# A change to a kernel

A Trainium2 kernel in raw Bass. Each change is traced through the code before it is run; then its result is given, and at the end why.

## The inputs

From the reference program:

~~~python
D_MODEL = 1024
BATCH = 1
SEQ = 2048
DEPTH = 1
D_LRU = D_MODEL // 2
D_CM = D_MODEL - D_LRU
D_MIX = D_LRU + D_CM
LRU_HEADS = 8
LRU_HEAD_DIM = D_LRU // LRU_HEADS
CM_GROUPS = 8
CONV_SHORT = 4
CONV_LONG = 31
LRU_C = 8.0
D_FF = ((8 * D_MODEL + 3 * 256 - 1) // (3 * 256)) * 256
D_IN = 2 * D_LRU + 2 * D_CM
EPS = 1e-6
kernel_name = "hymba_style_rglru_conformer_hybrid"
_drawn_inputs = setup_inputs
def setup_inputs(seed: int = 0) -> dict:
    key = jax.random.key(seed)
    ks = jax.random.split(key, 24)
    f32 = jnp.float32
    def nrm(k, shape, fan_in, scale=1.0):
        return jax.random.normal(k, shape, f32) * (scale * fan_in ** -0.5)
    def gain(k, shape):
        return 1.0 + 0.05 * jax.random.normal(k, shape, f32)
    def bias(k, shape):
        return 0.02 * jax.random.normal(k, shape, f32)
    u = jax.random.uniform(ks[9], (DEPTH, D_LRU), f32, 0.9, 0.999)
    a0 = u ** (1.0 / LRU_C)
    lru_lambda = jnp.log(a0) - jnp.log1p(-a0)
    return {
        "x": jax.random.normal(ks[0], (BATCH, SEQ, D_MODEL), f32),
        "norm_mix": gain(ks[1], (DEPTH, D_MODEL)),
        "w_in": nrm(ks[2], (DEPTH, D_MODEL, D_IN), D_MODEL),
        "conv4_w": nrm(ks[3], (DEPTH, CONV_SHORT, D_LRU), CONV_SHORT),
        "conv4_b": bias(ks[4], (DEPTH, D_LRU)),
        "gate_a_w": nrm(ks[5], (DEPTH, LRU_HEADS, LRU_HEAD_DIM, LRU_HEAD_DIM), LRU_HEAD_DIM),
        "gate_a_b": bias(ks[6], (DEPTH, D_LRU)),
        "gate_x_w": nrm(ks[7], (DEPTH, LRU_HEADS, LRU_HEAD_DIM, LRU_HEAD_DIM), LRU_HEAD_DIM),
        "gate_x_b": bias(ks[8], (DEPTH, D_LRU)),
        "lru_lambda": lru_lambda,
        "dw31_w": nrm(ks[10], (DEPTH, CONV_LONG, D_CM), CONV_LONG),
        "dw31_b": bias(ks[11], (DEPTH, D_CM)),
        "cm_ln_g": gain(ks[12], (DEPTH, D_CM)),
        "cm_ln_b": bias(ks[13], (DEPTH, D_CM)),
        "out_norm_lru": gain(ks[14], (DEPTH, D_LRU)),
        "out_norm_cm": gain(ks[15], (DEPTH, D_CM)),
        "w_out": nrm(ks[16], (DEPTH, D_MIX, D_MODEL), D_MIX, 0.5),
        "norm_ffn": gain(ks[17], (DEPTH, D_MODEL)),
        "w_gate": nrm(ks[18], (DEPTH, D_MODEL, D_FF), D_MODEL),
        "w_up": nrm(ks[19], (DEPTH, D_MODEL, D_FF), D_MODEL),
        "w_down": nrm(ks[20], (DEPTH, D_FF, D_MODEL), D_FF, 0.5),
        "norm_final": gain(ks[21], (D_MODEL,)),
    }
def setup_inputs(seed=0):
    import zlib
    import numpy as np
    out = dict(_drawn_inputs(seed))
    spreads = {}
    factors = {'gate_a_b': 8.0,
     'gate_x_b': 8.0,
     'dw31_b': 4.316,
     'cm_ln_g': 2.988,
     'cm_ln_b': 8.0,
     'out_norm_lru': 4.092,
     'out_norm_cm': 3.473,
     'norm_ffn': 3.088}
    for name, (base, spread) in spreads.items():
        noise = np.random.default_rng([zlib.crc32(name.encode()), seed]).standard_normal(out[name].shape)
        drawn = base * np.exp(spread * noise) if base else spread * noise
        out[name] = __import__('jax').numpy.asarray(drawn.astype(out[name].dtype))
    for name, factor in factors.items():
        out[name] = (out[name] * factor).astype(out[name].dtype)
    return out
~~~

## The kernel

This version passes the check below. Parts that the changes do not touch are left out, as marked.

~~~python
from contextlib import ExitStack
import concourse.bass as bass
from concourse import mybir
ALU = mybir.AluOpType
ACT = mybir.ActivationFunctionType
F32 = mybir.dt.float32
F32R = mybir.dt.float32r
BF16 = mybir.dt.bfloat16
P = 128
TILE = 512
KIB = 1024
EPS = 1e-6
LRU_C = 8.0
SCRATCH = 1024
def hybrid_block(nc, x, norm_mix, w_in, conv4_w, conv4_b, gate_a_w, gate_a_b, gate_x_w, gate_x_b,
                 lru_lambda, dw31_w, dw31_b, cm_ln_g, cm_ln_b, out_norm_lru, out_norm_cm,
                 w_out, norm_ffn, w_gate, w_up, w_down, norm_final, out):
    S, D = x.shape[1], x.shape[2]
    CH = conv4_b.shape[1]
    NJ = CH // P
    KD = D // P
# ... lines 22 to 24 left out
    NH = S // HALF
    NS = HALF // TILE
    NT = S // P
    TPH = HALF // P
    UNITS = NH * NJ
    PPAIRS = 2 * UNITS
    FI = F // P // 2
# ... lines 32 to 46 left out
    NR = R_ONC + 1
# ... lines 48 to 52 left out
    with ExitStack() as ctx:
        base = (nc.sbuf_base + 63) // 64 * 64
        def at(name, shape, dt, offset):
            return nc.alloc_sbuf_tensor_at(name, shape, dt, offset=base + offset)
        def sem(name):
            return ctx.enter_context(nc.semaphore(name))
# ... lines 59 to 62 left out
        wf_hi = [at(f"wf_hi{s}", [P, 2, KD, P], F32R, 16 * s * KIB) for s in range(2)]
        wf_lo = [at(f"wf_lo{s}", [P, 2, KD, P], F32R, (8 + 16 * s) * KIB) for s in range(2)]
# ... lines 65 to 68 left out
        w_hi = [at(f"w_hi{s}", [P, 2, KD, P], F32R, (64 + 16 * s) * KIB) for s in range(2)]
        w_lo = [at(f"w_lo{s}", [P, 2, KD, P], F32R, (72 + 16 * s) * KIB) for s in range(2)]
# ... lines 71 to 76 left out
        h2_hi = at("h2_hi", [P, KD, HALF], F32R, 64 * KIB)
        h2_lo = at("h2_lo", [P, KD, HALF], F32R, 96 * KIB)
        w_raw = [at(f"w_raw{s}", [P, 2, KD, P], F32, (128 + 8 * s) * KIB) for s in range(2)]
        t_hi = [at(f"t_hi{s}", [P, KD, P], F32R, (128 + 8 * s) * KIB) for s in range(2)]
        t_lo = [at(f"t_lo{s}", [P, KD, P], F32R, (132 + 8 * s) * KIB) for s in range(2)]
        uw = at("uw", [P, HALF], F32, 144 * KIB)
        su = at("su", [P, HALF], F32, 148 * KIB)
# ... lines 84 to 92 stand in the diff
        gw_raw = at("gw_raw", [P, NJ, 2, P], F32, 180 * KIB)
        acc2 = at("acc2", [P, HALF], F32, 180 * KIB)
        xl = at("xl", [P, HALF + 32], F32, 184 * KIB)
        glu = [at(f"glu{s}", [P, HALF + 32], F32, 184 * KIB + 4224 * (1 + s)) for s in range(2)]
        x2 = at("x2", [P, TPH, D], F32, 168 * KIB)
        nd = [at(f"nd{m}", [P, NJ, TILE], F32, o * KIB) for m, o in enumerate((168, 64, 144, 64))]
        nrs = [at(f"nrs{m}", [P, TILE], F32, o * KIB) for m, o in enumerate((176, 88, 94, 88))]
        ny = [at(f"ny{m}", [P, NJ, TILE], F32, o * KIB) for m, o in enumerate((200, 72, 152, 72))]
        nsq = [at(f"nsq{m}", [P, NJ, TILE], F32, o * KIB) for m, o in enumerate((208, 80, 160, 80))]
# ... lines 102 to 112 left out
        mean_w = small("mean_w", P)
# ... lines 114 to 119 left out
        rms = small("rms", 2 * NT)
# ... lines 121 to 130 left out
        ps = [ctx.enter_context(nc.psum_tensor(f"ps{b}", [P, TILE], F32)) for b in range(4)]
        acc = ctx.enter_context(nc.psum_tensor("acc", [P, HALF], F32))
        ps += [acc[:, 0:TILE], acc[:, TILE:HALF]]
        ps += [ctx.enter_context(nc.psum_tensor(f"ps{b}", [P, TILE], F32)) for b in (6, 7)]
        ps = [b[:, :] for b in ps]
# ... lines 136 to 152 left out
        s_aux_done = [sem(f"aux_done{b}") for b in range(2)]
# ... lines 154 to 179 left out
        s_yst = [sem(f"y_stored{s}") for s in range(2)]
        s_nld = [sem(f"norm_loaded{m}") for m in range(S // TILE)]
        s_fold = sem("chunks_summed")
        s_mean = sem("mean_done")
        s_dc = sem("centred")
        s_sq = sem("squares_ready")
        s_var = sem("var_done")
        s_nstd = sem("ln_std")
        s_dn = sem("ln_scaled")
        s_ysw = sem("swish_done")
        s_sq2 = sem("squares2_ready")
        s_sqy = sem("squares_lru_ready")
        s_rm1 = sem("rms_cm_done")
        s_rm2 = sem("rms_lru_done")
        s_rsty = sem("rms_lru_read")
        s_rsts = sem("rms_cm_read")
        s_rms = sem("rms_ready")
        s_yswst = [sem(f"swish_stored{m}") for m in range(S // TILE)]
# ... lines 198 to 200 left out
        s_out = [sem(f"out_bank_done{b}") for b in range(4)]
        s_outf = [sem(f"out_bank_read{b}") for b in range(4)]
        s_xr = [sem(f"residual_loaded{n}") for n in range(4)]
# ... lines 204 to 222 left out
        N0 = NJ + 1
        LEAD = 3
        even, odd = list(range(0, TAPS31, 2)), list(range(1, TAPS31, 2))
        TAP_ORDER = even[:LEAD]
# ... lines 227 to 233 stand in the diff
        TURN_FIRST = {(1, 0, 0): 0, (1, 0, 4): 1, (1, 1, 0): 2, (1, 1, 4): 3}
        GATES_REST = (0, 0, 5)
        NORM_BETWEEN = (1, 1, 2)
        TURN_LAST = {(0, 0, 0): NT - 2, (0, 0, 7): NT - 1}
        TURN_REST = {(0, 0, 1): 4, (0, 0, 5): 5, (0, 1, 1): 6, (0, 1, 5): 7}
        def aux_x(g):
# ... lines 240 to 246 stand in the diff
        def yb(w):
            return w % 2 + 2 * (w // TPH)
        AUX_USES = NT + NS * UNITS
        def turned(w):
            if w < TPH:
                return t_hi[w % 2], t_lo[w % 2], slice(0, P)
            return h2_hi, h2_lo, slice((w - TPH) * P, (w - TPH + 1) * P)
# ... lines 254 to 257 left out
        def _(sp_):
# ... lines 259 to 268 left out
            def load_x(g):
                if g >= 3:
                    sp_.wait_ge(s_aux_done[1], aux_x(g - 3) + 1)
                sp_.dma_start(xt[g % 3][:, :], xr[g]).then_inc(s_x[g % 3], 16)
            def store_unit(u):
# ... lines 274 to 277 left out
                sp_.dma_start(y_scr[j, :, h * HALF:(h + 1) * HALF], gel[u % 2][:, :]).then_inc(s_yst[u % 2], 16)
# ... lines 279 to 297 left out
            def load_norm(m):
                cols = slice(m * TILE, (m + 1) * TILE)
                sp_.dma_start(nd[m][:, :, :], d_scr[:, :, cols].rearrange("j p s -> p j s")).then_inc(s_nld[m], 16)
                sp_.dma_start(ny[m][:, :, :], y_scr[:, :, cols].rearrange("j p s -> p j s")).then_inc(s_nld[m], 16)
            def store_swish(m):
                cols = slice(m * TILE, (m + 1) * TILE)
                sp_.wait_ge(s_ysw, NJ * (m + 1))
                sp_.dma_start(d_scr[:, :, cols].rearrange("j p s -> p j s"), nd[m][:, :, :]).then_inc(s_yswst[m], 16)
            def units_stored(n):
                for s in range(2):
                    sp_.wait_ge(s_dst[s], 16 * n // 2)
                    sp_.wait_ge(s_yst[s], 16 * n // 2)
# ... lines 310 to 320 left out
            def load_y(w):
                if w >= 2:
                    sp_.wait_ge(s_ylo, w - 1)
                cols = slice(w * P, (w + 1) * P)
                sp_.dma_start(y_raw[yb(w)][:, 0:NJ], y_scr[:, :, cols].rearrange("j p s -> p j s")).then_inc(s_yl[w % 2], 16)
                sp_.dma_start(y_raw[yb(w)][:, NJ:KD], d_scr[:, :, cols].rearrange("j p s -> p j s")).then_inc(s_yl[w % 2], 16)
            def load_residual(w):
                i = w % TPH
                if w >= 4:
                    sp_.wait_ge(s_outf[0], w - 3)
                if w >= TPH:
                    sp_.wait_ge(s_x2st[i % 2], 16 * (i // 2 + 1))
                sp_.dma_start(x2[:, i], xr[w]).then_inc(s_xr[w % 4], 16)
            def store_h2(w):
                cols = slice(w * P, (w + 1) * P)
                sp_.wait_ge(s_hn, w + 1)
                sp_.dma_start(x2_scr[w], x2[:, w]).then_inc(s_x2st[w % 2], 16)
                sp_.wait_ge(s_h2lo, 2 * (w + 1))
                sp_.dma_start(hhi_scr[:, :, cols], f32(t_hi[w % 2][:, :, :])).then_inc(s_h2st[w % 2], 16)
                sp_.dma_start(hlo_scr[:, :, cols], f32(t_lo[w % 2][:, :, :])).then_inc(s_h2st[w % 2], 16)
            load_raw(2)
            load_raw(3)
            for u in range(UNITS):
# ... lines 344 to 364 left out
                if u == NJ:
                    units_stored(NJ)
                    sp_.wait_ge(s_aux_done[1], aux_x(NT - 1) + 1)
                    load_norm(0)
            sp_.wait_ge(s_rm2, 1)
# ... lines 370 to 375 stand in the diff
            load_y(2)
            load_y(3)
            store_unit(UNITS - 1)
            load_residual(3)
            units_stored(UNITS)
# ... lines 381 to 383 left out
            for w in range(NT):
                for m, first in NORM_STEP.items():
                    if w == first + 4:
                        store_swish(m)
                        sp_.wait_ge(s_yswst[m], 16)
                        sp_.wait_ge(s_rm2, m + 1)
                        sp_.wait_ge(s_rm1, m + 1)
                if 2 <= w < NT - 2:
                    load_y(w + 2)
                if w == 3:
                    sp_.wait_ge(s_rm2, 2)
                    sp_.wait_ge(s_rm1, 2)
# ... lines 396 to 410 left out
            for h in range(NH):
# ... lines 412 to 423 left out
                if h + 1 < NH:
                    for st in range(NS):
                        cols = slice(st * TILE, (st + 1) * TILE)
                        sp_.wait_ge(s_pair[2 * st + 1], PPAIRS + 2 * FI * (h + 1))
                        sp_.dma_start(f32(h2_hi[:, :, cols]), hhi_scr[:, :, cols]).then_inc(s_h2ld[st], 16)
                        sp_.dma_start(f32(h2_lo[:, :, cols]), hlo_scr[:, :, cols]).then_inc(s_h2ld[st], 16)
                for i in range(TPH):
# ... lines 431 to 433 left out
                    if h + 1 < NH:
                        sp_.dma_start(x2[:, i], x2_scr[i]).then_inc(s_x2ld, 16)
# ... lines 436 to 438 left out
        def _(pool):
# ... lines 440 to 456 left out
            def output(u):
                pool.wait_ge(s_h, u + 1)
                g.tensor_tensor(gel[u % 2][:, :], gel[u % 2][:, :], cv[u % 2][:, :], ALU.mult).then_inc(s_fin, 1)
            split_lo(0)
            split_lo(1)
            def gated(u):
                h, j = divmod(u, NJ)
                s = u % 2
                for st in range(NS):
# ... lines 466 to 468 left out
                    g.tensor_tensor(t, t, sg[:, st * TILE:(st + 1) * TILE], ALU.mult).then_inc(s_glu, 1)
# ... lines 470 to 476 left out
            def gated_input(u):
                pool.wait_ge(s_ir, NS * (u + 1))
                pool.wait_ge(s_clo, u + 1)
                g.tensor_tensor(cv[u % 2][:, :], cv[u % 2][:, :], ib[:, :], ALU.mult).then_inc(s_ic, 1)
            def decay(u):
                pool.wait_ge(s_te, 2 * (u + 1))
                g.tensor_tensor(uw[:, :], uw[:, :], one[:, 0:1].broadcast_to([P, HALF]), ALU.add).then_inc(s_p, 1)
                pool.wait_ge(s_p, 2 * u + 1)
                g.tensor_tensor(uw[:, :], uw[:, :], su[:, :], ALU.mult).then_inc(s_p, 1)
# ... lines 486 to 488 left out
                g.tensor_tensor(su[:, :], su[:, :], uw[:, :], ALU.mult).then_inc(s_q, 1)
            def scan_input(u):
                pool.wait_ge(s_root, u + 1)
                pool.wait_ge(s_ic, u + 1)
                g.tensor_tensor(su[:, :], su[:, :], cv[u % 2][:, :], ALU.mult).then_inc(s_sic, 1)
            def complete_d(u):
                pool.wait_ge(s_dcopy, u + 1)
                g.tensor_tensor(dst[u % 2][:, :], dst[u % 2][:, :], acc2[:, :], ALU.add).then_inc(s_dadd, 1)
            def fold(m, what):
                into = ny[m] if what == "lru" else nsq[m]
                source = nd[m] if what == "mean" else into
                pool.wait_ge(*{"mean": (s_nld[m], 32), "lru": (s_sqy, m + 1), "var": (s_sq, m + 1),
                               "cm": (s_sq2, m + 1)}[what])
                g.tensor_tensor(into[:, 0:2], source[:, 0:2], source[:, 2:4], ALU.add).then_inc(s_fold, 1)
                pool.wait_ge(s_fold, folded(m, what) - 1)
                g.tensor_tensor(into[:, 0], into[:, 0], into[:, 1], ALU.add).then_inc(s_fold, 1)
            gated(0)
            for u in range(UNITS):
# ... lines 507 to 512 left out
                    decay(u - 1)
                    scan_input(u - 1)
                if u == N0:
                    fold(0, "mean")
# ... lines 517 to 524 stand in the diff
                g.tensor_tensor(c_lo[:, :], cv[u % 2][:, :], f32(c_hi[:, :]), ALU.subtract).then_inc(s_clo, 1)
                if u >= 1:
                    output(u - 1)
                if u + 1 < UNITS:
                    gated(u + 1)
            def y_lo_part(w):
# ... lines 531 to 544 stand in the diff
            fold(1, "cm")
            for w in range(3, NT):
                y_lo_part(w)
                for m, first in NORM_STEP.items():
                    if w - first == 1:
                        fold(m, "mean")
                    if w - first == 2:
                        fold(m, "var")
                        fold(m, "lru")
                    if w - first == 4:
                        fold(m, "cm")
# ... lines 556 to 571 left out
        def _(act):
# ... lines 573 to 587 left out
            def x_hi(g):
                i = g % TPH
                for b in range(2):
                    act.wait_ge(s_aux_done[b], aux_x(g) + 1)
# ... lines 592 to 595 left out
                    a.copy(h_hi[:, 4 * b:4 * b + 4, i * P:(i + 1) * P],
                           ps[6 + b].rearrange("p (k s) -> p k s", k=4)).then_inc(s_hhi, 1)
# ... lines 598 to 602 left out
            def squares_lru(m):
                act.wait_ge(s_nld[m], 32)
                a.activation(ny[m][:, :, :], ny[m][:, :, :], ACT.Square).then_inc(s_sqy, 1)
            def squares_cm(m):
                act.wait_ge(s_dc, m + 1)
                a.activation(nsq[m][:, :, :], nd[m][:, :, :], ACT.Square).then_inc(s_sq, 1)
            def norm_std(m, bank):
                act.wait_ge(s_var, m + 1)
                a.activation(nrs[m][:, :], ps[bank], ACT.Sqrt, bias=eps[:, 0:1]).then_inc(s_nstd, 1)
            def norm_rms_lru(m, bank):
                act.wait_ge(s_rm2, m + 1)
                a.activation(rms[:, 8 * m:8 * m + 8:2], ps[bank][:, 0:4], ACT.Sqrt, bias=eps[:, 0:1]).then_inc(s_rsty, 1)
            def norm_rms_cm(m, bank):
                act.wait_ge(s_rm1, m + 1)
                a.activation(rms[:, 8 * m + 1:8 * m + 8:2], ps[bank][:, 0:4], ACT.Sqrt, bias=eps[:, 0:1]).then_inc(s_rsts, 1)
            def norm_swish(m):
# ... lines 619 to 623 left out
                a.activation(nsq[m][:, :, :], nd[m][:, :, :], ACT.Square).then_inc(s_sq2, 1)
            def evacuate(u, st, first):
                s = u % 2
                cols = slice(st * TILE, (st + 1) * TILE)
                done = 2 * u + (1 if first else 2)
                act.wait_ge(s_pair[2 * st], done)
                if first:
# ... lines 631 to 633 left out
                    a.copy(glu[s][:, PAD31 + st * TILE:PAD31 + (st + 1) * TILE], ps[2 * st]).then_inc(s_free[2 * st], 1)
                else:
                    if st == 0 and u >= 1:
                        act.wait_ge(s_conv4, u)
                    a.copy(xl[:, PAD4 + st * TILE:PAD4 + (st + 1) * TILE], ps[2 * st]).then_inc(s_free[2 * st], 1)
                act.wait_ge(s_pair[2 * st + 1], done)
                if first:
                    if u >= 1:
                        act.wait_ge(s_glu, (NS + 1) * (u - 1) + st + 1)
                    a.activation(sg[:, cols], ps[2 * st + 1], ACT.Sigmoid).then_inc(s_free[2 * st + 1], 1)
                else:
                    if st == 0 and u >= 2:
                        act.wait_ge(s_yst[s], 16 * (u // 2))
                    a.activation(gel[s][:, cols], ps[2 * st + 1], ACT.Gelu_apprx_tanh).then_inc(s_free[2 * st + 1], 1)
# ... lines 648 to 659 left out
            def gates(u):
                j = u % NJ
                for st in range(NS):
                    cols = slice(st * TILE, (st + 1) * TILE)
                    act.wait_ge(s_aux_done[0], aux_g(u, st) + 1)
                    if st == 0 and u >= 1:
                        act.wait_ge(s_h, u)
                    a.activation(uw[:, cols], ps[6], ACT.Sigmoid, bias=col(j, R_BA)).then_inc(s_rr, 1)
                    act.wait_ge(s_aux_done[1], aux_g(u, st) + 1)
# ... lines 669 to 674 stand in the diff
                a.activation(su[:, :], uw[:, :], ACT.Tanh, scale=rate[:, j:j + 1]).then_inc(s_te, 1)
                a.activation(uw[:, :], uw[:, :], ACT.Exp, scale=rate2[:, j:j + 1]).then_inc(s_te, 1)
            def root(u):
                act.wait_ge(s_q, 2 * (u + 1))
                a.activation(su[:, :], su[:, :], ACT.Sqrt, scale=-1.0).then_inc(s_root, 1)
                a.activation(uw[:, :], uw[:, :], ACT.Identity, scale=-1.0, bias=1.0).then_inc(s_a, 1)
            def c_split(u):
                act.wait_ge(s_conv4, u + 1)
                if u >= 1:
                    act.wait_ge(s_aux_done[1], aux_g(u - 1, NS - 1) + 1)
# ... lines 685 to 697 left out
            for u in range(UNITS):
                evacuate(u, 0, True)
                evacuate(u, 1, True)
                if 2 * u + 2 < PPAIRS:
# ... lines 702 to 711 stand in the diff
                if u == N0 + 2:
                    norm_swish(0)
                evacuate(u, 0, False)
                if u == NJ - 1:
# ... lines 716 to 738 left out
                if u == N0:
                    squares_lru(0)
                    squares_cm(0)
                if u == N0 + 1:
                    norm_std(0, 7)
                    norm_rms_lru(0, 6)
                if u == N0 + 2:
# ... lines 746 to 754 left out
                ins.then_inc(s_whi, 1)
            def y_split(w):
                act.wait_ge(s_yl[w % 2], 32 * (w // 2 + 1))
                if w >= 2:
                    act.wait_ge(s_out[3], w - 1)
                a.copy(y_hi[yb(w)][:, :, :], y_raw[yb(w)][:, :, :]).then_inc(s_yhi, 1)
# ... lines 761 to 777 stand in the diff
                if used is not None:
                    act.wait_ge(s_pair[3], used)
                a.copy(wf_hi[b][:, :, :, :], w_raw[b][:, :, :, :]).then_inc(s_whi, 1)
            def down_hi(loaded, used):
                act.wait_ge(s_wd, loaded)
                if used is not None:
                    act.wait_ge(s_out[3], used)
                a.copy(wd_hi[:, :, :], wd_raw[:, :, :]).then_inc(s_wdhi, 1)
            def h2_hi(w):
                hi, _, cols = turned(w)
# ... lines 788 to 793 left out
                for b in range(2):
                    act.wait_ge(s_tr[b], w + 1)
                    a.copy(hi[:, 4 * b:4 * b + 4, cols],
                           ps[6 + b].rearrange("p (k s) -> p k s", k=4)).then_inc(s_h2hi, 1)
            for w in range(NT):
# ... lines 799 to 815 left out
                if w == NT - 1:
                    act.wait_ge(s_out[1], NT)
# ... lines 818 to 820 left out
                act.wait_ge(s_outf[3], w + 1)
# ... lines 822 to 824 left out
            act.wait_ge(s_out[3], NT)
# ... lines 826 to 828 left out
            def gate_and_hidden(h, i, more):
                for b in range(2):
                    pairs = PPAIRS + 2 * FI * h + b + 1
                    for st in range(NS):
                        n = 2 * b + st
                        act.wait_ge(s_pair[2 * st], pairs + 2 * i)
                        a.activation(act_gate[n][:, :], ps[2 * st], ACT.Silu).then_inc(s_free[2 * st], 1)
                        act.wait_ge(s_free[2 * st + 1], pairs + 2 * i)
                        if n % 2 == 0:
                            act.wait_ge(s_out[3], NT + 4 * FI * h + 4 * i)
                        a.copy(f_hi[b][:, st * TILE:(st + 1) * TILE], act_gate[n][:, :]).then_inc(s_fhi, 1)
                    if more:
                        ffn_hi(b, 16 * (Q0 + 2 * FI * h + 4) + 32 * i, pairs + 2 * i)
            for h in range(NH):
# ... lines 843 to 847 left out
                for t in range(TPH):
                    bank, use = (2 * t + 1) % 4, (2 * t + 1) // 4
# ... lines 850 to 858 left out
        def _(dve):
# ... lines 860 to 872 left out
            def x_lo(g):
                i = g % TPH
                for b in range(2):
                    dve.wait_ge(s_hhi, 2 * g + b + 1)
                    cols = slice(i * P, (i + 1) * P)
# ... lines 878 to 917 left out
            def norm_centre(m, bank):
                dve.wait_ge(s_mean, m + 1)
                v.tensor_tensor(nd[m][:, :, :], nd[m][:, :, :], ps[bank][:, None, :].broadcast_to([P, NJ, TILE]),
                                ALU.subtract).then_inc(s_dc, 1)
            def norm_scale(m):
                dve.wait_ge(s_nstd, m + 1)
                step(v.reciprocal(nrs[m][:, :], nrs[m][:, :]))
                dve.wait_ge(s_sq, m + 1)
                v.tensor_tensor(nd[m][:, :, :], nd[m][:, :, :], nrs[m][:, None, :].broadcast_to([P, NJ, TILE]),
                                ALU.mult).then_inc(s_dn, 1)
            def norm_rms(m):
                dve.wait_ge(s_rsty, m + 1)
                dve.wait_ge(s_rsts, m + 1)
                v.reciprocal(rms[:, 8 * m:8 * m + 8], rms[:, 8 * m:8 * m + 8]).then_inc(s_rms, 1)
# ... lines 932 to 941 left out
            def scan(u):
# ... lines 943 to 948 left out
                v.tensor_tensor_scan(cv[s][:, :], uw[:, :], su[:, :], 0.0 if h == 0 else hl[:, j:j + 1],
                                     ALU.mult, ALU.add).then_inc(s_h, 1)
# ... lines 951 to 954 left out
            def put(u, place, *steps_):
                between.setdefault((u, place), []).extend(steps_)
            T0 = TPH
            for place, steps_ in ((4, (("norm", T0),)), (5, (("norm", T0 + 1),)), (6, (("norm", T0 + 2),)),
# ... lines 959 to 963 left out
                put(NJ - 1, place, *steps_)
            def w_out_lo(n):
                q = PPAIRS + n
                dve.wait_ge(s_whi, q + 1)
                for e in range(2):
                    k = 2 * n + e
                    ins = v.scalar_tensor_tensor(out=wo_lo[:, k], in0=w_raw[q % 2][:, e].rearrange("p k c -> p (k c)"),
# ... lines 971 to 976 stand in the diff
                last = [0, 0]
                for place, k in enumerate(TAP_ORDER):
                    for what, g in between.get((u, place), ()):
                        (x_norm if what == "norm" else x_lo)(g)
                    if place == {NJ - 1: CONV4_AT_X, UNITS - 1: CONV4_AT_LAST}.get(u, CONV4_AT):
                        conv4(u)
                    if place == CENTRE_AT and u == N0:
# ... lines 984 to 989 stand in the diff
                        if u == N0 + 1:
                            norm_scale(0)
                        if u == UNITS - 1:
                            norm_centre(1, 6)
                            norm_rms(0)
                    e = k % 2
                    sum_ = (acc, acc2)[e]
                    if k == 0:
# ... lines 998 to 1000 left out
                        ins = v.tensor_scalar(sum_[:, :], t[:, 0:HALF], col(j, R_DW), col(j, R_DWB), ALU.mult, ALU.add)
                    elif k == 1:
                        if u >= 1:
                            dve.wait_ge(s_dadd, u)
                        ins = v.tensor_scalar(sum_[:, :], t[:, 1:1 + HALF], col(j, R_DW + 1), None, ALU.mult)
                    else:
                        dve.wait_ge(s_dve, steps[0] if place == TAPS31 - 1 else last[e])
                        ins = v.scalar_tensor_tensor(out=sum_[:, :], in0=t[:, k:k + HALF], scalar=col(j, R_DW + k),
                                                     in1=sum_[:, :], op0=ALU.mult, op1=ALU.add)
                    if place == TAPS31 - 1:
# ... lines 1011 to 1015 left out
            for u in range(UNITS):
                conv31(u)
            scan(UNITS - 1)
            def h2_lo(w):
                i = w % TPH
                hi, lo, cols = turned(w)
                for b in range(2):
                    dve.wait_ge(s_h2hi, 2 * w + b + 1)
                    v.tensor_tensor(lo[:, 4 * b:4 * b + 4, cols], ps[6 + b].rearrange("p (k s) -> p k s", k=4),
# ... lines 1025 to 1045 stand in the diff
                    h2_lo(w - 1)
                dve.wait_ge(s_std2, w + 1)
                step(v.reciprocal(rstd[:, w:w + 1], rstd[:, w:w + 1]))
                if w == 0:
                    dve.wait_ge(s_gmix, 32)
                    dve.wait_ge(s_rm1, 1)
                if w >= 2:
                    dve.wait_ge(s_tr[1], w - 1)
                v.scalar_tensor_tensor(out=hn[w % 2][:, :], in0=x2[:, i], scalar=rstd[:, w:w + 1], in1=g_row[:, :],
                                       op0=ALU.mult, op1=ALU.mult).then_inc(s_hn, 1)
                for m, first in NORM_STEP.items():
# ... lines 1057 to 1060 left out
                    if w - first == 4:
                        norm_rms(m)
            h2_lo(NT - 1)
            def hidden(h, i):
                for b in range(2):
                    pairs = PPAIRS + 2 * FI * h + b + 1
                    for st in range(NS):
                        n = 2 * b + st
                        done = 4 * FI * h + n + 1
# ... lines 1070 to 1073 left out
                        dve.wait_ge(s_fhi, done + 4 * i)
# ... lines 1075 to 1077 left out
            def down_sum(h, i, e):
                t, dh = divmod(e, 2)
                bank, use = e % 4, e // 4
                if e == 0:
                    for q in range(4):
                        dve.wait_ge(s_outf[q], NT + 4 * FI * h + 4 * i)
                    if h:
                        dve.wait_ge(s_x2ld, 16 * TPH)
                dve.wait_ge(s_out[bank], NT + 4 * FI * h + use + 1 + 4 * i)
                v.tensor_tensor(x2[:, t, dh * TILE:(dh + 1) * TILE], x2[:, t, dh * TILE:(dh + 1) * TILE],
                                ps[4 + bank], ALU.add).then_inc(s_outf[bank], 1)
            def final_row(h, t):
# ... lines 1090 to 1096 left out
                v.scalar_tensor_tensor(out=hn[n % 2][:, :], in0=x2[:, t], scalar=rstd[:, t:t + 1], in1=gfin[:, :],
                                       op0=ALU.mult, op1=ALU.mult).then_inc(s_o, 1)
# ... lines 1099 to 1112 left out
        def _(pe):
            def product(bank, lhs, rhs, chunks, start=True, stop=True, before=None):
                for n, c in enumerate(chunks):
# ... lines 1116 to 1120 left out
                    mm = pe.matmul(bank, lhs[1](c), rhs[0](c), start=False, stop=last)
                return mm
            def pair(whi, wlo, hhi, hlo, used, tile_ready=None, turn=None):
                for st in range(NS):
                    cols = slice(st * TILE, (st + 1) * TILE)
                    if tile_ready:
                        tile_ready(st)
                    for e in range(2):
                        if used is not None:
                            pe.wait_ge(s_free[2 * st + e], used)
                        product(ps[2 * st + e],
                                (lambda k: whi[:, e, k], lambda k: wlo[:, e, k]),
                                (lambda k: hhi[:, k, cols], lambda k: hlo[:, k, cols]),
                                range(KD), before=turn and (lambda k: turn(st, e, k))).then_inc(s_pair[2 * st + e], 1)
            def turn_x(g):
                pe.wait_ge(s_xn, g + 1)
                for b in range(2):
                    free_aux(b, aux_x(g))
                    for k in range(4):
                        c = (4 * b + k) * P
                        mm = pe.transpose(ps[6 + b][:, k * P:(k + 1) * P], xt[g % 3][:, c:c + P], ident[:, :])
                    mm.then_inc(s_aux_done[b], 1)
            def free_aux(b, use):
                turned = sum(aux_x(g) < use for g in range(NT))
                gates = sum(aux_g(u, st) < use for u in range(UNITS) for st in range(NS))
                if turned:
# ... lines 1147 to 1169 stand in the diff
            for j in range(NJ):
                mm = pe.transpose(ps[3][:, j * NR:(j + 1) * NR], par_rows[0:NR, j * P:(j + 1) * P], ident[0:NR, 0:NR])
            mm.then_inc(s_part, 1)
            for g in range(1, TPH // 2):
                turn_x(g)
            def project(q):
                h, r = divmod(q, 2 * NJ)
                pe.wait_ge(s_wlo, q + 1)
                def tiles(st):
                    pe.wait_ge(s_hlo, 2 * (h * TPH + (st + 1) * TILE // P))
                    if q == 0 and st == 1:
                        pe.wait_ge(s_parc, 1)
                def turn(st, e, k):
                    if q % 2 == 1 and q > 1 and (st, e, k) == GATES_REST:
                        gates_tile(q // 2 - 1, 1)
                    if q in (2 * N0 + 2, 2 * N0 + 4) and (st, e, k) == NORM_BETWEEN:
                        pe.wait_ge(s_rr, NS * (q // 2 - 1))
                        pe.wait_ge(s_ir, NS * (q // 2 - 1))
                        if q == 2 * N0 + 2:
                            norm_mean(0, 6)
# ... lines 1190 to 1197 left out
            def gates_ready(u):
# ... lines 1199 to 1201 left out
                if u == N0:
                    pe.wait_ge(s_dc, 1)
                if u == N0 + 1:
                    pe.wait_ge(s_rsty, 1)
                    pe.wait_ge(s_nstd, 1)
                if u == N0 + 2:
                    pe.wait_ge(s_rsts, 1)
            def gates_tile(u, st):
                j = u % NJ
                cols = slice(st * TILE, (st + 1) * TILE)
                for e in range(2):
                    free_aux(e, aux_g(u, st))
                    product(ps[6 + e], (lambda c: gw_hi[:, j, e], lambda c: gw_lo[:, j, e]),
                            (lambda c: c_hi[:, cols], lambda c: c_lo[:, cols]), range(1)
                            ).then_inc(s_aux_done[e], 1)
            for u in range(UNITS):
# ... lines 1218 to 1220 left out
                    gates_tile(u - 1, 0)
                project(2 * u + 1)
            pe.wait_ge(s_rr, NS * (UNITS - 1))
            norm_sums_cm(0, 6)
# ... lines 1225 to 1246 stand in the diff
                for m, first in NORM_STEP.items():
                    if w - first == 2:
                        pe.wait_ge(*((s_rsts, 2) if m == 2 else (s_rsty, 3)))
                        norm_var(m, 5)
                    if w - first == 3:
                        pe.wait_ge(s_nstd, m + 1)
                        norm_sums_lru(m, 5)
                    if w - first == 4:
                        pe.wait_ge(s_dc, 4)
                        if m == 3:
                            pe.wait_ge(s_rsts, 3)
                        norm_sums_cm(m, 4)
            for w in range(NT):
# ... lines 1260 to 1269 stand in the diff
                        if w:
                            pe.wait_ge(s_outf[e], w)
                        product(ps[e],
                                (lambda k: y_hi[b][:, k], lambda k: y_lo[b][:, k]),
                                (lambda k: wo_hi[:, k, cols], lambda k: wo_lo[:, k, cols]),
# ... lines 1275 to 1283 stand in the diff
                    pe.wait_ge(s_dcopy, UNITS)
                    norm_mean(2, 4)
                if w == NORM_STEP[3]:
                    pe.wait_ge(s_dc, 3)
                    norm_mean(3, 4)
# ... lines 1289 to 1292 left out
            def last_tiles(st):
                pe.wait_ge(s_h2lo, 2 * (TPH + (st + 1) * TILE // P))
                for e in range(2):
                    pe.wait_ge(s_outf[2 * st + e], NT)
            def iteration(h, i, first=False):
# ... lines 1298 to 1304 left out
                for t0 in range(0, TPH, 2):
                    for c in range(2):
# ... lines 1307 to 1310 left out
                        for e in range(4):
                            t, dh = t0 + e // 2, e % 2
                            rows, cols = slice(t * P, (t + 1) * P), slice(dh * TILE, (dh + 1) * TILE)
                            if c == 0:
                                pe.wait_ge(s_outf[e], NT + 4 * FI * h + t0 // 2 + 4 * i)
                            mm = product(ps[4 + e], (lambda n: f_hi[n][:, rows], lambda n: f_lo[n][:, rows]),
                                         (lambda n: wd_hi[:, n, cols], lambda n: wd_lo[:, n, cols]),
                                         [c], start=c == 0, stop=c == 1)
                            if c == 1:
                                mm.then_inc(s_out[e], 1)
            pe.wait_ge(s_rsty, 4)
# ... lines 1322 to 1347 left out
~~~

## The check

Each version is built for the chip and then run in the instruction-level simulator with its race detector on. The run must end, and the outputs must be finite and agree with the reference within bounds. A version can fail by a data race, a semaphore race, a deadlock, NaN or inf, wrong values, a read of memory that it has not written, or a refusal by the build. The simulator fills memory that was never written with NaN and refuses most reads of bytes that still belong to an earlier tile.

## Change 1, to the kernel above

~~~diff
--- before.py
+++ after.py
@@ -84,9 +84,9 @@
         ib = at("ib", [P, HALF], F32, 152 * KIB)
         sg = at("sg", [P, HALF], F32, 156 * KIB)
         dst = [at(f"dst{s}", [P, HALF], F32, (160 + 4 * s) * KIB) for s in range(2)]
-        y_raw = [at(f"y_raw{n}", [P, KD, P], F32, o * KIB) for n, o in enumerate((90, 104, 144, 148))]
-        y_hi = [at(f"y_hi{n}", [P, KD, P], F32R, o * KIB) for n, o in enumerate((112, 120, 152, 160))]
-        y_lo = [at(f"y_lo{n}", [P, KD, P], F32R, o * KIB) for n, o in enumerate((116, 124, 156, 164))]
+        y_raw = [at(f"y_raw{n}", [P, KD, P], F32, o * KIB) for n, o in enumerate((90, 112, 144, 148))]
+        y_hi = [at(f"y_hi{n}", [P, KD, P], F32R, o * KIB) for n, o in enumerate((96, 120, 152, 160))]
+        y_lo = [at(f"y_lo{n}", [P, KD, P], F32R, o * KIB) for n, o in enumerate((104, 124, 156, 164))]
         wd_raw = at("wd_raw", [P, 2, D], F32, 144 * KIB)
         act_gate = [at(f"act_gate{n}", [P, TILE], F32, (152 + 2 * n) * KIB) for n in range(4)]
         xt = [at(f"xt{s}", [P, D], F32, (168 + 4 * s) * KIB) for s in range(3)]
@@ -227,7 +227,8 @@
         for n in range(len(odd)):
             TAP_ORDER += [odd[n]] + even[LEAD + n:LEAD + n + 1]
         CONV4_AT, SCAN_AT, CENTRE_AT, LATE_AT = 19, 21, 24, 27
-        W_OUT_AT = (16, 18, 24, 26)
+        W_OUT_AT = (14, 16, 19, 21)
+        ROW0_AT = 28
         CONV4_AT_X = 17
         CONV4_AT_LAST, SCAN_AT_LAST = 12, 13
         NORM_STEP = {2: 2, 3: 4}
@@ -240,7 +241,7 @@
             return g if g < TPH else g + NS * (NJ - 1)
         def aux_g(u, st):
             return (TPH if u < NJ - 1 else NT) + NS * u + st
-        FOLDS = [(m, what) for m in range(2) for what in ("mean", "lru", "var", "cm")]
+        FOLDS = [(0, "mean"), (0, "lru"), (0, "var"), (1, "cm")]
         FOLDS += [(2, "mean"), (2, "var"), (2, "lru"), (3, "mean"), (2, "cm"), (3, "var"), (3, "lru"), (3, "cm")]
         def folded(m, what):
             return 2 * (FOLDS.index((m, what)) + 1)
@@ -370,6 +371,7 @@
             sp_.dma_start(g_row[:, :], norm_ffn.broadcast_to([P, D])).then_inc(s_gmix, 16)
             sp_.dma_start(gfin[:, :], norm_final.rearrange("(a d) -> a d", a=1).broadcast_to([P, D])
                           ).then_inc(s_gfin, 16)
+            sp_.wait_ge(s_aux_done[1], AUX_USES)
             load_y(1)
             for w in range(3):
                 load_residual(w)
@@ -517,8 +519,6 @@
                 if u == N0 + 1:
                     fold(0, "lru")
                     fold(0, "var")
-                if u == N0 + 2:
-                    fold(0, "cm")
                 if 2 * u + 3 < PPAIRS:
                     split_lo(2 * u + 3)
                 pool.wait_ge(s_chi, u + 1)
@@ -531,14 +531,11 @@
                 pool.wait_ge(s_yhi, w + 1)
                 g.tensor_tensor(y_lo[yb(w)][:, :, :], y_raw[yb(w)][:, :, :], f32(y_hi[yb(w)][:, :, :]),
                                 ALU.subtract).then_inc(s_ylo, 1)
-            fold(1, "mean")
             gated_input(UNITS - 1)
             y_lo_part(0)
             decay(UNITS - 1)
             y_lo_part(1)
-            fold(1, "lru")
             scan_input(UNITS - 1)
-            fold(1, "var")
             y_lo_part(2)
             complete_d(UNITS - 1)
             output(UNITS - 1)
@@ -669,6 +666,8 @@
                     if st == 0 and u >= 1:
                         act.wait_ge(s_ic, u)
                     a.activation(ib[:, cols], ps[7], ACT.Sigmoid, bias=col(j, R_BX)).then_inc(s_ir, 1)
+            def gate_functions(u):
+                j = u % NJ
                 act.wait_ge(s_rr, NS * (u + 1))
                 if u == 0:
                     act.wait_ge(s_rate, 3)
@@ -702,10 +701,12 @@
                     split_hi(2 * u + 2)
                 if u >= NJ:
                     gates(u - 1)
+                    gate_functions(u - 1)
                     copy_d(u - 1)
                 elif u >= 1:
                     copy_d(u - 1)
                     gates(u - 1)
+                    gate_functions(u - 1)
                 if u == NJ - 1:
                     for g in range(TPH, TPH + 3):
                         x_std(g)
@@ -761,17 +762,19 @@
             w_out_hi(0)
             w_out_hi(1)
             gates(UNITS - 1)
+            act.wait_ge(s_yst[0], 16 * UNITS // 2)
             y_split(0)
+            gate_functions(UNITS - 1)
             w_out_hi(2)
             w_out_hi(3)
             squares_lru(1)
             y_split(1)
+            root(UNITS - 1)
+            y_split(2)
             squares_cm(1)
-            root(UNITS - 1)
+            norm_rms_lru(1, 7)
             copy_d(UNITS - 1)
-            y_split(2)
-            norm_std(1, 7)
-            norm_rms_lru(1, 6)
+            norm_std(1, 6)
             Q0 = PPAIRS + WOQ
             def ffn_hi(b, loaded, used):
                 act.wait_ge(s_w[b], loaded)
@@ -971,6 +974,23 @@
                                                  scalar=w_out_gain(k), in1=f32(wo_hi[:, k]),
                                                  op0=ALU.mult, op1=ALU.subtract)
                 ins.then_inc(s_wlo, 1)
+            def add_row(w):
+                if w == 4:
+                    norm_rms(1)
+                if w % 4 == 0:
+                    dve.wait_ge(s_rms, w // 4 + 1)
+                dve.wait_ge(s_xr[w % 4], 16 * (w // 4 + 1))
+                row = x2[:, w % TPH]
+                for group in range(2):
+                    for dh in range(2):
+                        e = 2 * group + dh
+                        cols = slice(dh * TILE, (dh + 1) * TILE)
+                        dve.wait_ge(s_out[e], w + 1)
+                        if group:
+                            dve.wait_ge(s_outf[dh], w + 1)
+                        v.scalar_tensor_tensor(out=row[:, cols], in0=ps[e],
+                                               scalar=rms[:, 2 * w + group:2 * w + group + 1],
+                                               in1=row[:, cols], op0=ALU.mult, op1=ALU.add).then_inc(s_outf[e], 1)
             def conv31(u):
                 j = u % NJ
                 t = glu[u % 2]
@@ -984,6 +1004,8 @@
                         norm_centre(0, 6)
                     if u >= 1 and place == (SCAN_AT_LAST if u == UNITS - 1 else SCAN_AT):
                         scan(u - 1)
+                    if u == UNITS - 1 and place == ROW0_AT:
+                        add_row(0)
                     if u == UNITS - 1 and place in W_OUT_AT:
                         w_out_lo(W_OUT_AT.index(place))
                     if place == LATE_AT:
@@ -1025,21 +1047,8 @@
                                     f32(hi[:, 4 * b:4 * b + 4, cols]), ALU.subtract).then_inc(s_h2lo, 1)
             for w in range(NT):
                 i, g = w % TPH, w
-                if w == 4:
-                    norm_rms(1)
-                if w % 4 == 0:
-                    dve.wait_ge(s_rms, w // 4 + 1)
-                dve.wait_ge(s_xr[w % 4], 16 * (w // 4 + 1))
-                for group in range(2):
-                    for dh in range(2):
-                        e = 2 * group + dh
-                        cols = slice(dh * TILE, (dh + 1) * TILE)
-                        dve.wait_ge(s_out[e], w + 1)
-                        if group:
-                            dve.wait_ge(s_outf[dh], w + 1)
-                        v.scalar_tensor_tensor(out=x2[:, i, cols], in0=ps[e],
-                                               scalar=rms[:, 2 * g + group:2 * g + group + 1],
-                                               in1=x2[:, i, cols], op0=ALU.mult, op1=ALU.add).then_inc(s_outf[e], 1)
+                if w:
+                    add_row(w)
                 if w == 0:
                     norm_scale(1)
                 if w >= 1:
@@ -1147,23 +1156,34 @@
                     pe.wait_ge(s_hlo, 2 * (turned - 1) + b + 1)
                 if gates:
                     pe.wait_ge(s_rr if b == 0 else s_ir, gates)
+            def summed(m, what):
+                if (m, what) in FOLDS:
+                    pe.wait_ge(s_fold, folded(m, what))
+                    return (ny if what == "lru" else nsq)[m], 1
+                tile, ready = {"mean": (nd[m], s_nld[m]), "lru": (ny[m], s_sqy),
+                               "var": (nsq[m], s_sq), "cm": (nsq[m], s_sq2)}[what]
+                pe.wait_ge(ready, 32 if what == "mean" else m + 1)
+                return tile, NJ
+            def norm_rows(m, what, bank, done):
+                tile, chunks = summed(m, what)
+                for j in range(chunks):
+                    mm = pe.matmul(ps[bank], mean_w[:, :], tile[:, j], start=j == 0, stop=j == chunks - 1)
+                mm.then_inc(done, 1)
+            def norm_columns(m, what, bank, done):
+                tile, chunks = summed(m, what)
+                for t in range(TILE // P):
+                    for j in range(chunks):
+                        mm = pe.matmul(ps[bank][:, t:t + 1], tile[:, j, t * P:(t + 1) * P], mean_w[:, 0:1],
+                                       start=j == 0, stop=j == chunks - 1)
+                mm.then_inc(done, 1)
             def norm_mean(m, bank):
-                pe.wait_ge(s_fold, folded(m, "mean"))
-                pe.matmul(ps[bank], mean_w[:, :], nsq[m][:, 0], start=True, stop=True).then_inc(s_mean, 1)
+                norm_rows(m, "mean", bank, s_mean)
             def norm_var(m, bank):
-                pe.wait_ge(s_fold, folded(m, "var"))
-                pe.matmul(ps[bank], mean_w[:, :], nsq[m][:, 0], start=True, stop=True).then_inc(s_var, 1)
-            def norm_sums(bank, squares, done):
-                for t in range(TILE // P):
-                    mm = pe.matmul(ps[bank][:, t:t + 1], squares[:, 0, t * P:(t + 1) * P], mean_w[:, 0:1],
-                                   start=True, stop=True)
-                mm.then_inc(done, 1)
+                norm_rows(m, "var", bank, s_var)
             def norm_sums_lru(m, bank):
-                pe.wait_ge(s_fold, folded(m, "lru"))
-                norm_sums(bank, ny[m], s_rm2)
+                norm_columns(m, "lru", bank, s_rm2)
             def norm_sums_cm(m, bank):
-                pe.wait_ge(s_fold, folded(m, "cm"))
-                norm_sums(bank, nsq[m], s_rm1)
+                norm_columns(m, "cm", bank, s_rm1)
             pe.wait_ge(s_init, 10)
             turn_x(0)
             pe.wait_ge(s_par, 16 * 11)
@@ -1225,22 +1245,25 @@
             gates_ready(UNITS - 1)
             for st in range(NS):
                 gates_tile(UNITS - 1, st)
-            free_aux(0, AUX_USES)
-            norm_mean(1, 6)
             def turn_h2(w):
                 pe.wait_ge(s_hn, w + 1)
                 for b in range(2):
                     if w:
                         pe.wait_ge(s_h2lo, 2 * (w - 1) + b + 1)
                     else:
-                        pe.wait_ge(s_rsty if b == 0 else s_nstd, 2)
+                        pe.wait_ge(s_nstd if b == 0 else s_rsty, 2)
                     for k in range(4):
                         c = (4 * b + k) * P
                         mm = pe.transpose(ps[6 + b][:, k * P:(k + 1) * P], hn[w % 2][:, c:c + P], ident[:, :])
                     mm.then_inc(s_tr[b], 1)
+            free_aux(0, AUX_USES)
+            norm_mean(1, 6)
             for b in range(4):
                 pe.wait_ge(s_free[b], PPAIRS)
             def norm_steps(w):
+                if w == 1:
+                    pe.wait_ge(s_dc, 2)
+                    norm_var(1, 6)
                 if w == NORM_STEP[2] + 1:
                     pe.wait_ge(s_dcopy, UNITS)
                     norm_sums_cm(1, 5)
@@ -1260,10 +1283,10 @@
                 b = yb(w)
                 pe.wait_ge(s_ylo, w + 1)
                 for group in range(2):
+                    if group:
+                        norm_steps(w)
                     if w == 0:
                         pe.wait_ge(s_wlo, PPAIRS + WOQ // 2 * (group + 1))
-                    if group:
-                        norm_steps(w)
                     for dh in range(2):
                         e = 2 * group + dh
                         cols = slice(dh * TILE, (dh + 1) * TILE)
@@ -1275,9 +1298,7 @@
                                 range(group * NJ, (group + 1) * NJ)).then_inc(s_out[e], 1)
                 if w == 0:
                     free_aux(1, AUX_USES)
-                    norm_var(1, 7)
-                    pe.wait_ge(s_dc, 2)
-                    norm_sums_lru(1, 6)
+                    norm_sums_lru(1, 7)
                 if 1 <= w < NT - 1:
                     turn_h2(w - 1)
                 if w == NORM_STEP[2]:
~~~

### Trace

1. Hunks in order.
- `y_raw[1]` moves from 104 to 112 KiB, `y_hi[0]` from 112 to 96, `y_lo[0]` from 116 to 104.
- `W_OUT_AT` becomes (14,16,19,21); `ROW0_AT = 28` is new.
- `FOLDS` loses (0,cm), (1,mean), (1,lru), (1,var).
- SP gains `wait_ge(s_aux_done[1], AUX_USES)` before `load_y(1)`.
- Pool drops those four folds.
- ACT splits `gates` into `gates` and `gate_functions`, adds a wait on `s_yst[0]`, and reorders its tail; `norm_rms_lru(1,7)` and `norm_std(1,6)` swap banks.
- DVE gets `add_row(w)`; row 0 runs inside `conv31(UNITS - 1)`.
- PE sums four chunks itself where there is no fold. `norm_var(1,6)` moves into `norm_steps(1)`, and `norm_sums_lru(1,7)` follows w=0.

2. Constants. D_LRU = 512, so NJ = 4 and KD = 8; with HALF = 1024, NH = 2, UNITS = 8, PPAIRS = 16, N0 = 5, NT = 16, TPH = 8, NS = 2. AUX_USES = 16 + 2·8 = 32. On PE, `turn_x` runs for 16 tiles and `gates_tile` 16 times, each adding one to `s_aux_done[1]`, so 32 is reached exactly by `gates_tile(7, 1)`.

3. Addresses. Each y tile takes 8·128·4 = 4 KiB. New set: raw0 90–94, hi0 96–100, lo0 104–108, raw1 112–116, hi1 120–124, lo1 124–128. None overlap one another. Former tenants of 96–128 are in lines 71 to 76, left out. What is visible: `y_split(0)` now waits `s_yst[0]` ≥ 16·8//2 = 64, which is the stores of units 0, 2, 4, 6. Store 6 follows unit 6's output, which reads `gel[0]` and `cv[0]`. `y_lo_part(0)` waits `s_yhi`, so it also follows. Thus either of those buffers at 96 or 104 is finished. For 112, the SP wait at 32 follows every PE read of `c_hi` and `c_lo`, the gate operands. The waits suit those tenants, though the left-out lines hold the proof.

4. Later reuse of the same slots. `y_split(2)` writes hi0 only after `s_out[3]` ≥ 1, so PE finished row 0. `y_lo_part(2)` follows `s_yhi` ≥ 3. `load_y(3)` waits `s_ylo` ≥ 2 before refilling raw1. Rows 8 and up use slots 2 and 3, so row 7 is the last user of slots 0 and 1, and writes to `h2_lo` over 96–128 come after PE has passed row 7.

5. Fold counting. Pool runs (0,mean), (0,lru), (0,var), then (1,cm). After that w=3 gives (2,mean); w=4 (2,var),(2,lru); w=5 (3,mean); w=6 (2,cm),(3,var),(3,lru); w=8 (3,cm). This equals `FOLDS`. `folded(1,"cm")` = 8, and the pool's inner wait is 7 after six earlier increments plus one. PE's `norm_mean(2,4)` waits 10. All agree.

6. Unfolded sums: does every chunk have a writer? (0,cm): `s_sq2` ≥ 1 follows the Square over all of `nsq[0]`. (1,mean): `s_nld[1]` ≥ 32, two DMAs of 16. (1,lru): `s_sqy` ≥ 2, all of `ny[1]`. (1,var): `s_sq` ≥ 2. Four chunks accumulated through PE equal the old add followed by one matmul. In `norm_columns` four column groups share a bank, each with `start` at j=0. The Trainium skill's PSUM page says that such a start clears bits over the bank and not data; each column is complete before the next starts, so nothing is lost. `norm_centre(1,6)` overwrites `nd[1]` only after `s_mean` ≥ 2, the read having completed.

7. Bank 6 on PE: `gates_tile(7,·)`, `free_aux(0, 32)` (which waits `s_rr` ≥ 16), `norm_mean(1,6)`, then at w=1 `s_dc` ≥ 2, `norm_var(1,6)`, then `turn_h2(0)` with b=0 waiting `s_nstd` ≥ 2. Each reader ends first. Bank 7: `free_aux(1, 32)` waits `s_ir` ≥ 16, `norm_sums_lru(1,7)`, and `turn_h2(0)` b=1 waits `s_rsty` ≥ 2. The swap of waits matches the swap of banks.

8. Can DVE at place 28 stop for ever? `add_row(0)` needs four things. `s_rms` ≥ 1 comes from `norm_rms(0)` at place 27. `s_xr[0]` ≥ 16 comes from SP after `s_aux_done[1]` ≥ 32 and `load_y(1)`; neither needs taps past 28. `s_out[0..3]` ≥ 1 need PE row 0: `s_ylo` ≥ 1 and `s_wlo` ≥ 18 and 20. `s_wlo` 20 comes from `w_out_lo(3)` at place 21, earlier on the same queue. Place 27 needs `s_mean` ≥ 2, which PE issues before row 0. No cycle there.

9. Places 14 to 21. `w_out_lo(0)` and (1) need `w_out_hi(0)`, (1), issued after ACT's loop; that loop needs `conv4(7)` at place 12 and `scan(6)` at 13, both earlier. `w_out_lo(2)` at 19 needs `w_out_hi(2)`, after `y_split(0)`, hence store 6: `output(6)` waits `s_h` ≥ 7, from place 13, and `complete_d(6)` waits `copy_d(6)`, inside ACT's loop. This closes. SP's exact order in lines 344 to 364 is left out.

10. ACT tail against PE. `gates(7)`, `y_split(0)`, `gate_functions(7)`, `w_out_hi(2)`, (3), `squares_lru(1)`, `y_split(1)` (`load_y(1)`), `root(7)` (`s_q` ≥ 16 from pool's `decay(7)`, which precedes `y_lo_part(1)`), `y_split(2)` (`s_out[3]` ≥ 1 from row 0), `squares_cm(1)` (`s_dc` ≥ 2, place 27), `norm_rms_lru(1,7)` (after row 0), `copy_d(7)` (after the taps), `norm_std(1,6)`. The last needs `norm_var` at PE row 1, which needs `s_outf[0]` ≥ 1 from `add_row(0)`, `s_ylo` ≥ 2 and `s_sq` ≥ 2; all are earlier. DVE's `norm_scale(1)` then waits `s_nstd` ≥ 2, after `scan(7)`, whose input pool makes after `root(7)`. Pool's `y_lo_part(2)` needs only `y_split(2)`. The chain runs out without a loop.

11. Early row 0 in memory. `x2[:, 0]` is 168–172 KiB, over `nd[0]` at 168–176. The last reader, the `s_sq2` Square, is awaited by PE in `norm_sums_cm(0,6)` before the unit-7 gate matmuls, so SP's wait at 32 orders it. `store_swish(0)` must also have read `nd[0]`; its SP line is left out for m=0. Row 0 avoids `acc2` (180), `xl` and `glu`, still live at place 28. Row 3 is loaded only after `store_unit(7)`.

12. `add_row` values: for w=0 columns 0 and 1 of `rms`, `s_outf[dh]` awaited before group 1 rereads the row. In the final loop `if w:` skips row 0, so each row is added once. Taps keep `last` and `steps`, which `add_row` does not touch. It has one PSUM tensor input, within the VectorE rule.

13. `s_wlo` has increments from pool and DVE. DVE's first is behind `s_whi` ≥ 17, after ACT's evacuation of pair 15, by when PE has passed `s_wlo` ≥ 16. No wait can be met early.

14. Weighing: counts, banks and the wait chains close. The riskiest access is the moved `y_raw[1]` at 112 KiB, closed by `sp_.wait_ge(s_aux_done[1], AUX_USES)`, along with `y_hi[0]` behind `s_yst[0]`. The residue is the unseen layout and SP order. The forecast is a pass.

Verdict before the run: it passes the check (chance of passing: 85 in 100).

### Result

The version passed the check.

## Why change 1 passed

A near version read memory that it had not written, or went out of bounds:

~~~text
RuntimeError: Attempt to read data for sbuf tensor c_hi_71 (id: 28) accessed memory that's potentially conflicting with
  - y_hi0_93 (line 56, 
~~~

From that version to this one (the hunks that bear on the fault; 4 others are left out):

~~~diff
--- before.py
+++ after.py
@@ -85,7 +85,7 @@
         sg = at("sg", [P, HALF], F32, 156 * KIB)
         dst = [at(f"dst{s}", [P, HALF], F32, (160 + 4 * s) * KIB) for s in range(2)]
-        y_raw = [at(f"y_raw{n}", [P, KD, P], F32, o * KIB) for n, o in enumerate((90, 104, 144, 148))]
-        y_hi = [at(f"y_hi{n}", [P, KD, P], F32R, o * KIB) for n, o in enumerate((112, 120, 152, 160))]
-        y_lo = [at(f"y_lo{n}", [P, KD, P], F32R, o * KIB) for n, o in enumerate((116, 124, 156, 164))]
+        y_raw = [at(f"y_raw{n}", [P, KD, P], F32, o * KIB) for n, o in enumerate((90, 112, 144, 148))]
+        y_hi = [at(f"y_hi{n}", [P, KD, P], F32R, o * KIB) for n, o in enumerate((96, 120, 152, 160))]
+        y_lo = [at(f"y_lo{n}", [P, KD, P], F32R, o * KIB) for n, o in enumerate((104, 124, 156, 164))]
         wd_raw = at("wd_raw", [P, 2, D], F32, 144 * KIB)
         act_gate = [at(f"act_gate{n}", [P, TILE], F32, (152 + 2 * n) * KIB) for n in range(4)]
@@ -372,4 +372,5 @@
             sp_.dma_start(gfin[:, :], norm_final.rearrange("(a d) -> a d", a=1).broadcast_to([P, D])
                           ).then_inc(s_gfin, 16)
+            sp_.wait_ge(s_aux_done[1], AUX_USES)
             load_y(1)
             for w in range(3):
@@ -756,7 +761,9 @@
                 a.copy(y_hi[yb(w)][:, :, :], y_raw[yb(w)][:, :, :]).then_inc(s_yhi, 1)
             w_out_hi(0)
-            y_split(0)
             w_out_hi(1)
             gates(UNITS - 1)
+            act.wait_ge(s_yst[0], 16 * UNITS // 2)
+            y_split(0)
+            gate_functions(UNITS - 1)
             w_out_hi(2)
             w_out_hi(3)
~~~

The easiest break was a y tile landing on `c_hi` before its last read. In the near version `y_hi[0]` stood at 112 KiB and `y_split(0)` stood between `w_out_hi(0)` and `w_out_hi(1)`, ahead of `gates(UNITS - 1)`, with no wait printed there for the gate products. The message reports a read of `c_hi` that conflicts with `y_hi0`; the reader is likely the PE `product` in `gates_tile(7, ...)`, though the instruction is cut off and the pool's `c_lo` subtraction also reads `c_hi`.

Here 112 KiB holds `y_raw[1]`, whose load sits behind `sp_.wait_ge(s_aux_done[1], AUX_USES)`: 16 turned tiles plus 16 gate tiles make 32, reached by the last gate tile. `y_split(0)` now writes 96 KiB and follows `gates(UNITS - 1)`, whose wait `aux_g(7, 1) + 1` is also 32, plus `act.wait_ge(s_yst[0], 16 * UNITS // 2)`, 64.

The passing kernel also had `y_hi[0]` at 112 KiB, but there `y_split(0)` followed `gates(UNITS - 1)`. The rule, from the message, is that a tensor's bytes may not be rewritten by another tensor before the last read of the value they hold. The code supplies the order.

The trace in hindsight. The forecast was right. Step 3 decided it: the wait for 32 puts the new owner of 112 KiB behind every gate read. No step on which the forecast rests is false. Step 11 is wrong to call `xl` still live at place 28: `conv4(7)`, the reader that ACT's writes of `xl` wait for, has run at place 12. Step 9 says that ACT's loop needs `scan(6)`, but no printed wait in that loop does: the wait for it, `s_h` ≥ 7, stands in `gates(7)`, after the loop. Step 3 took the tenants of 96 to 128 KiB from left-out lines; the near message confirms `c_hi` overlapping `y_hi[0]` at 112 KiB. Which tensors lie under 96 and 104 KiB stays unprinted. Step 3 did not mention that `y_split(0)` stands behind `gates(UNITS - 1)`, as it did before the change, though step 10 lists that order. The doubts over the SP order in steps 9 and 11 rested on left-out lines; the passing run settles them for the simulator only, and chip behaviour is not run.

To carry over. When a tile at a fixed address is moved or written earlier, find the last read of the bytes it takes over, on every engine, and check that a wait or an explicit drain puts its writer behind that read's completion, directly or through other engines; the count waited for must not be reachable before that read completes.
